# A change to a kernel

A Trainium2 kernel in Tile. Each change is traced through the code before it is run; then its result is given, and at the end why.

## The inputs

From the reference program:

~~~python
D_MODEL = 1024
BATCH = 1
SEQ = 256
DEPTH = 1
GRID_W = 64
CTX_LEN = 256
ATTN_WIDTH = 512
N_HEADS = 8
N_KV_HEADS = 2
HEAD_DIM = ATTN_WIDTH // N_HEADS
KV_REP = N_HEADS // N_KV_HEADS
KV_WIDTH = N_KV_HEADS * HEAD_DIM
CONV_WIDTH = D_MODEL - ATTN_WIDTH
CONV_HEADS = 8
CONV_K = 3
MIX_WIDTH = ATTN_WIDTH + CONV_WIDTH
IN_COLS = ATTN_WIDTH + 2 * KV_WIDTH + 3 * CONV_WIDTH
ROPE_THETA = 10000.0
ROPE_AXIS_DIM = HEAD_DIM // 2
ROPE_FREQS = ROPE_AXIS_DIM // 2
Q_BLOCK = 128
N_GROUPS = 4
EXPERTS_PER_GROUP = 8
N_EXPERTS = N_GROUPS * EXPERTS_PER_GROUP
TOP_K = 2
D_EXPERT = 768
MOE_BLOCK = 128
N_MOD = 6
EPS = 1e-6
N_META = 16
CHUNK = 128
PAD = CHUNK - N_META
RET_HEADS = 4
RET_DK = D_MODEL // RET_HEADS
RET_DV = 2 * RET_DK
SB_HEADS = D_MODEL // 64
SB_DH = 64
D_FF = -(-8 * D_MODEL // (3 * 256)) * 256
ROPE_BASE = 10000.0
NORM_EPS = 1e-6
GN_EPS = 1e-5
PROJ_WIDTH = sum(PROJ_SPLIT)
_drawn_inputs = setup_inputs
def setup_inputs(seed=0):
    out = dict(first_inputs(seed))
    for name, value in second_inputs(seed + 1).items():
        if name != "x":
            out[name + "_2"] = value
    return out
def setup_inputs(seed=0):
    import zlib
    import numpy as np
    out = dict(_drawn_inputs(seed))
    spreads = {}
    factors = {'norm1_g': 3.33,
     'q_norm_g': 8.0,
     'k_norm_g': 6.264,
     'attn_out_g': 4.248,
     'conv_out_g': 7.474,
     'norm2_g': 3.214,
     'norm_mix_post_2': 3.342,
     'norm_ffn_pre_2': 3.456,
     'norm_ffn_post_2': 4.617}
    for name, (base, spread) in spreads.items():
        noise = np.random.default_rng([zlib.crc32(name.encode()), seed]).standard_normal(out[name].shape)
        drawn = base * np.exp(spread * noise) if base else spread * noise
        out[name] = __import__('jax').numpy.asarray(drawn.astype(out[name].dtype))
    for name, factor in factors.items():
        out[name] = (out[name] * factor).astype(out[name].dtype)
    return out
~~~

## The kernel

This version passes the check below. Parts that the changes do not touch are left out, as marked.

~~~python
import math
from contextlib import ExitStack
import numpy as np
import concourse.bass as bass
import concourse.tile as tile
from concourse import mybir
from concourse._compat import with_exitstack
F32 = mybir.dt.float32
F32R = mybir.dt.float32r
BF = mybir.dt.bfloat16
AF = mybir.ActivationFunctionType
ALU = mybir.AluOpType
AX = mybir.AxisListType
PSUM = bass.MemoryType.PSUM
D = 1024
NE = 32
DE = 768
CAP = 32
EPS = 1e-6
GN_EPS = 1e-5
PIECE = 1024
RN = 3072
RB = 6
RB2 = 6
def weave(dense, steps, at=None):
    def cost(f):
        return getattr(f, "cost", 1.0)
    if at is None:
        sd, ss = sum(map(cost, dense)), sum(map(cost, steps))
        at, i, cd, cs = [], 0, cost(dense[0]), 0.0
        for st in steps:
            while i < len(dense) - 1 and cd / sd <= cs / ss:
                i += 1
                cd += cost(dense[i])
            at.append(i)
            cs += cost(st)
    j = 0
    while j < len(steps) and at[j] < 0:
        steps[j]()
        j += 1
    for i, d in enumerate(dense):
        d()
        while j < len(steps) and at[j] <= i:
            steps[j]()
            j += 1
    for st in steps[j:]:
        st()
def costs(c, f):
    f.cost = c
    return f
PK = {
# ... lines 52 to 58 stand in the diff
@with_exitstack
def block_pair_kernel(ctx: ExitStack, tc: tile.TileContext, A, out, dbg=None, stop=None):
    nc = tc.nc
    V, S, T, SP = nc.vector, nc.scalar, nc.tensor, nc.sync
    dbg = dbg or {}
    def dump(name, ap):
        if name in dbg:
            SP.dma_start(dbg[name], ap)
    const = ctx.enter_context(tc.tile_pool(name="const", bufs=1))
    mid_stack = ctx.enter_context(ExitStack())
    raw = ctx.enter_context(tc.tile_pool(name="raw", bufs=RB))
    hlp = [None, PIECE]
    PO = nc.gpsimd
    cnt = [0]
    def nm(s):
        cnt[0] += 1
        return f"{s}_{cnt[0]}"
    extra = {"pool": None, "n": 0}
    def raw_tile():
        pool = raw
        if extra["pool"]:
            pool = extra["pool"] if extra["n"] % (RB + RB2) >= RB else raw
            extra["n"] += 1
        return pool.tile([128, RN], F32, tag="raw", name=nm("raw"))
    def load_raw(src, n=RN):
        t = raw_tile()
        SP.dma_start(t[:, :n], src)
        return t[:, :n]
    def kview(ap, k):
        return ap.rearrange("p (k n) -> p k n", k=k)
    def split_w(ap, shape):
        n = int(np.prod(shape))
        h = hlp[0].tile([128, hlp[1]], F32R, tag="wh", name=nm("wh"))
# ... lines 92 to 95 left out
        S.activation(hv, ap, AF.Copy)
        V.tensor_sub(lv, ap, hv)
        return hv, lv
    def pk_load(name, pool, eng):
        n = sum(int(np.prod(sh)) for _, sh in PK[name])
        t = pool.tile([128, n], F32, tag=name, name=name, bufs=1)
        eng.dma_start(t, A[name])
        parts, o = {}, 0
        for p, sh in PK[name]:
            n = int(np.prod(sh))
            parts[p] = t[:, o:o + n] if len(sh) == 1 else kview(t[:, o:o + n], sh[0])
            o += n
        return parts
    def bcast_row(ap, n):
        return bass.AP(tensor=ap.tensor, offset=ap.offset, ap=[[0, 128], [1, n]])
    def rms_scale(pool, ss, m, n, P=128, eps=EPS):
        bf = 1 if m > 64 else 2
        v = pool.tile([P, m], F32, tag=f"rms_v{m}", name=nm("rv"), bufs=bf)
        r = pool.tile([P, m], F32, tag=f"rms_r{m}", name=nm("rr"), bufs=bf)
        t = pool.tile([P, m], F32, tag=f"rms_t{m}", name=nm("rt"), bufs=bf)
        V.tensor_scalar(v, ss, 1.0 / n, eps, op0=ALU.mult, op1=ALU.add)
        S.activation(t, v, AF.Ln)
        S.activation(r, t, AF.Exp, scale=-0.5)
        V.tensor_mul(t, r, r)
        V.tensor_mul(t, t, v)
        V.tensor_scalar(t, t, -0.5, 1.5, op0=ALU.mult, op1=ALU.add)
        V.tensor_mul(r, r, t)
        return r
    S.preload_act_table_set("natural_log_exp_and_others")
    pk = pk_load("pk_a", const, SP)
    ident, cc, n1g, bsel = pk["ident"], pk["cc"], pk["norm1_g"], pk["bsel"][:4]
    x_sb = const.tile([128, 2, D], F32, tag="x_sb", name="x_sb")
    mid = mid_stack.enter_context(tc.tile_pool(name="mid", bufs=1, side="right"))
# ... lines 129 to 134 stand in the diff
    with ExitStack() as p1:
        big = p1.enter_context(tc.tile_pool(name="big", bufs=1, side="right"))
        sm = p1.enter_context(tc.tile_pool(name="sm", bufs=2, side="right"))
        hlp[:] = [p1.enter_context(tc.tile_pool(name="hl1", bufs=2, side="right")), PIECE]
        pq = p1.enter_context(tc.tile_pool(name="pq", bufs=8, space=PSUM))
        def bank(shape):
            t = pq.tile([128, 512], F32, tag="pq", name=nm("pq"))
            v = t[:shape[0], :int(np.prod(shape[1:]))]
            return kview(v, shape[1]) if len(shape) == 3 else v
        sc = sm.tile([128, 8, 2], F32, tag="sc", name="sc")
        S.activation(sc, cc, AF.Exp, scale=-1.0)
        V.tensor_scalar(sc, sc, 1.0, None, op0=ALU.add)
        V.reciprocal(sc, sc)
        cst = sm.tile([128, 8, 32], F32, tag="cst", name="cst", bufs=1)
        V.memset(cst, 0.0)
        V.tensor_mul(cst[:, :, 0:2], sc, cc)
        x_raw = {}
        def load_tok(src, name, keep):
            for t in range(2):
                xt = keep[:, t, :]
                SP.dma_start(xt, src[t * 128:(t + 1) * 128, :])
                x_raw[name, t] = xt
        modp, bm = {}, {}
        hcs = [slice(0, 512), slice(512, 1024)]
        def bias_load(G, eng):
            bm[G] = sm.tile([4, 256], F32, tag="bmod", name=nm("bmod"))
            eng.dma_start(bm[G], A["b_mod"][:, G])
        bias_load(0, SP)
        load_tok(A["x"], "x", x_sb)
        pkb = pk_load("pk_b", sm, PO)
        def mod_unit(G, u):
            def f():
                if u == 0:
                    modp[G] = bank([128, 256])
                    if G:
                        bias_load(G, PO)
                po = modp[G]
                kn = min(3, 8 - 3 * u)
                rt = kview(load_raw(A["w_mod"][G][:, u * RN:u * RN + kn * 1024], kn * 1024), 4 * kn)
                if u == 0:
                    for c in range(4):
                        T.matmul(po[32 * c:32 * c + 32], bsel[:, c], bm[G], start=True, stop=False,
                                 tile_position=(0, 32 * c))
                for k in range(kn):
                    for c in range(4):
                        T.matmul(po[32 * c:32 * c + 32], cst[:, 3 * u + k], rt[:, 4 * k + c], start=False,
                                 stop=(3 * u + k == 7), tile_position=(0, 32 * c))
                if u == 2:
                    mr = sm.tile([128, 256], F32, tag="mrow", name=nm("mrow"))
                    V.tensor_copy(mr, po)
                    modp[G] = mr
            return costs(1.5, f)
        def mod_row(G, use):
            def f():
                for hf in range(2):
                    pb = bank([128, 512])
                    for c in range(2):
                        p = 32 * (2 * hf + c)
                        T.matmul(pb[:, c * 256:(c + 1) * 256], ident[:, p:p + 1].to_broadcast([128, 128]), modp[G],
# ... lines 194 to 199 stand in the diff
                xnT[name] = t8("T" + name)
            dst, xt = xnT[name], x_raw[name, t]
            xn = sm.tile([128, D], F32, tag="xn", name=nm("xn"), bufs=1)
            ss = sm.tile([128, 1], F32, tag="ss", name=nm("ss"))
            S.activation(xn, xt, AF.Square, accum_out=ss)
            r = rms_scale(sm, ss, 1, D)
            V.tensor_scalar(xn, xt, r, None, op0=ALU.mult)
            xv = xn.rearrange("p (q j) -> p j q", j=8)
            for g in range(2):
                pt = bank([128, 4, 128])
                for j in range(4):
                    T.transpose(pt[:, j], xv[:, 4 * g + j], ident)
                S.activation(dst[:, 4 * g:4 * g + 4, t * 128:(t + 1) * 128], pt, AF.Copy)
        norm_T("x", 0)
        norm_T("x", 1)
        def mod_cols(hf):
            pcol = bank([128, 2, 128])
            for jj in range(2):
                T.transpose(pcol[:, jj], modp[hf][:, jj * 128:(jj + 1) * 128], ident)
            cl = sm.tile([128, 2, 4, 2], F32, tag="cols", name=nm("cols"))
            pv = pcol.rearrange("p j (c m) -> p c j m", c=4)
            for i in range(2):
                for b in range(2):
                    V.tensor_copy(cl[:, 0, 2 * b:2 * b + 2, i], pv[:, b, :, i])
                    V.scalar_tensor_tensor(cl[:, 1, 2 * b:2 * b + 2, i], pv[:, 2 + b, :, i], 1.0,
                                           n1g[:, 4 * hf + 2 * b:4 * hf + 2 * b + 2], op0=ALU.add, op1=ALU.mult)
            return cl
        load_tok(A["ctx"], "c", c_raw)
        for u in range(3):
            mod_unit(0, u)()
        rt_q, rt_k = [sm.tile([128, 2, 2, 64], F32, tag=f"rt_{n}", name=f"rt_{n}", bufs=1) for n in "qk"]
        for i, tb in enumerate((rt_q, rt_k)):
            for j, src in enumerate((pkb["cosF"], pkb["sinS"])):
                V.tensor_mul(tb[:, j], src, pkb["qkg"][:, 2 * i + j, None, :].to_broadcast([128, 2, 64]))
# ... lines 234 to 236 left out
        AS = mid.tile([128, 2, D], F32, tag="AS", name="AS")
        A2b, sh2b = AS[:, 0], AS[:, 1]
        n2g = sm.tile([128, D], F32, tag="xn", name="n2g", bufs=1)
        def use_copy(dst):
            return lambda pb, cs: S.activation(dst()[:, cs], pb, AF.Copy)
        def use_scale(pb, cs):
            V.scalar_tensor_tensor(A2b[:, cs], pb, 1.0, n2g[:, cs], op0=ALU.add, op1=ALU.mult)
# ... lines 244 to 247 left out
        def modulate(k, name):
# ... lines 249 to 252 left out
            V.tensor_scalar(src, src, sc_, sh, op0=ALU.mult, op1=ALU.add)
            V.tensor_sub(hL[name][:, k], src, hH[name][:, k])
        qk_ps = [bank([128, 512]) for _ in range(2)]
        kv_ps = [bank([128, 256]) for _ in range(2)]
        kvc_ps = [bank([128, 256]) for _ in range(2)]
        for hf in range(2):
            rt = kview(load_raw(A["w_in"][0][:, hf * RN:(hf + 1) * RN]), 4)
# ... lines 260 to 262 left out
            ahead_w = [split_w(rt[:, k], (768,)) for k in range(1)]
            cols[hf] = mod_cols(hf)
            for k in range(4):
# ... lines 266 to 268 left out
                if k < 3:
                    ahead_w.append(split_w(rt[:, k + 1], (768,)))
# ... lines 271 to 285 left out
        ssq = sm.tile([128, 24], F32, tag="ssq", name="ssq")
        for t in range(2):
            S.activation(ks[:, t], kvc_ps[t][:, 0:128], AF.Copy)
            S.activation(ks[:, 2 + t], kv_ps[t][:, 0:128], AF.Copy)
            S.activation(vs[:, t], kvc_ps[t][:, 128:256], AF.Copy)
            S.activation(vs[:, 2 + t], kv_ps[t][:, 128:256], AF.Copy)
            S.activation(qs[:, t], qk_ps[t], AF.Copy)
        kv = ks.rearrange("p t (h d) -> p (t h) d", d=64)
        r24 = {}
        def k_sq():
            sqk = sm.tile([128, 512], F32, tag="ropt", name="sqk", bufs=1)
            S.activation(sqk, ks.rearrange("p t c -> p (t c)"), AF.Square)
            V.tensor_reduce(ssq[:, 16:24], sqk.rearrange("p (h d) -> p h d", d=64), axis=AX.X, op=ALU.add)
        def q_sq():
            for t in range(2):
                sqt = sm.tile([128, 512], F32, tag="ropt", name=nm("sqt"), bufs=1)
                S.activation(sqt, qs[:, t], AF.Square)
                V.tensor_reduce(ssq[:, 8 * t:8 * t + 8], sqt.rearrange("p (h d) -> p h d", d=64), axis=AX.X, op=ALU.add)
        def norms():
            r = rms_scale(sm, ssq, 24, 64)
            V.tensor_mul(kv, kv, r[:, 16:24, None].to_broadcast([128, 8, 64]))
            r24["q"] = sm.tile([128, 16], F32, tag="rq8", name="rq8", bufs=1)
            V.tensor_scalar(r24["q"], r[:, 0:16], 0.125, None, op0=ALU.mult)
            V.tensor_mul(kv[:, 0:4], kv[:, 0:4], pkb["qkg"][:, 2, None, :].to_broadcast([128, 4, 64]))
        def rope(xt, t, n, tb):
            tmp = sm.tile([128, 512], F32, tag="ropt", name=nm("ropt"), bufs=1)
            xv = xt.rearrange("p (h a s f) -> p h a s f", a=2, s=2, f=16)
# ... lines 313 to 315 left out
            for s in range(2):
                V.tensor_mul(tv[:, :, :, s], xv[:, :, :, 1 - s],
                             sv[:, None, :, s].to_broadcast([128, h, 2, 16]))
            xf = xt.rearrange("p (h d) -> p h d", d=64)
            V.tensor_mul(xf, xf, tb[:, 0, t, None, :].to_broadcast([128, h, 64]))
# ... lines 321 to 324 left out
        def k_T():
            pt = bank([128, 4, 128])
            for b in range(4):
                T.transpose(pt[:, b], ks[:, b], ident)
            S.activation(kview(kT, 4), pt, AF.Copy)
        def q_rope(t):
            return lambda: rope(qs[:, t], t, 512, rt_q)
        def q_T(t):
            def f():
                pt = bank([128, 4, 128])
                for b in range(4):
                    T.transpose(pt[:, b], qs[:, t, b * 128:(b + 1) * 128], ident)
                S.activation(qT[:, :, t * 128:(t + 1) * 128], pt, AF.Copy)
            return f
        cw, cog, aog, selh, selhT = (pkb[n] for n in ("conv_w", "conv_out_g", "attn_out_g", "selh", "selhT"))
        cv = big.tile([128, 4, 256], F32, tag="cv", name="cv")
        prs = {}
        vpad = sm.tile([128, 258], F32, tag="vpad", name="vpad", bufs=1)
        V.memset(vpad, 0.0)
        cvt = {}
        def conv_unit(ch, w3):
            def f():
# ... lines 347 to 350 left out
                po = bank([128, 256])
# ... lines 352 to 355 left out
                if w3 < 2:
                    sb = sm.tile([128, 256], F32, tag=f"cv{w3}", name=nm("cvs"), bufs=1)
                    S.activation(sb, po, AF.Copy)
# ... lines 359 to 362 left out
                y = sm.tile([128, 256], F32, tag="cvq", name=nm("cvy"), bufs=1)
                V.tensor_scalar(y, vpad[:, 0:256], cw[:, ch, 0:1], None, op0=ALU.mult)
                V.scalar_tensor_tensor(y, vpad[:, 1:257], cw[:, ch, 1:2], y, op0=ALU.mult, op1=ALU.add)
                V.scalar_tensor_tensor(y, vpad[:, 2:258], cw[:, ch, 2:3], y, op0=ALU.mult, op1=ALU.add)
                V.tensor_mul(cv[:, ch], gb_, y)
            return costs(2.6, f)
        mHL = {}
        def head_sq(src, name):
            prs[name] = bank([8, 256])
            for b in range(4):
                sq = sm.tile([128, 256], F32, tag="cvq", name=nm("cvq"), bufs=1)
                S.activation(sq, src[:, b], AF.Square)
                T.matmul(prs[name], selh[:, b], sq, start=(b == 0), stop=(b == 3))
        def head_r(name):
            prs[name] = rms_scale(sm, prs[name], 256, 1, P=8)
        def head_norm(src, name, g, b0, b):
# ... lines 379 to 382 left out
            pb = bank([128, 256])
            T.matmul(pb, selhT[:8, b], prs[name], start=True, stop=True)
            V.scalar_tensor_tensor(src[:, b], src[:, b], g[:, b:b + 1], pb, op0=ALU.mult, op1=ALU.mult)
            S.activation(mH[:, b0 + b], src[:, b], AF.Copy)
            V.tensor_sub(mL[:, b0 + b], src[:, b], mH[:, b0 + b])
        at = {}
        def sm_S(g, t, i):
            def f():
                gp = slice(g * 64, (g + 1) * 64)
                po = bank([128, 512])
                T.matmul(po, qT[gp, i, t * 128:(t + 1) * 128], kT[gp, :], start=True, stop=True)
                mx = sm.tile([128, 1], F32, tag="mx", name=nm("mx"), bufs=3)
                V.tensor_reduce(mx, po, axis=AX.X, op=ALU.max)
                rq = r24["q"][:, t * 8 + 2 * i + g:t * 8 + 2 * i + g + 1]
                V.tensor_scalar(mx, mx, rq, -1.0, op0=ALU.mult, op1=ALU.mult)
                Pt = sm.tile([128, 512], F32, tag="Pm", name=nm("Pm"), bufs=2)
                sm_ = sm.tile([128, 1], F32, tag="smx", name=nm("smx"), bufs=3)
                S.activation(Pt, po, AF.Exp, bias=mx, scale=rq, accum_out=sm_)
                V.reciprocal(sm_, sm_)
                V.tensor_scalar(Pt, Pt, sm_, None, op0=ALU.mult)
                at[g, t, i] = Pt
            return f
        def sm_T(g, t, i):
            def f():
# ... lines 407 to 409 left out
                pt = bank([128, 4, 128])
                for b in range(4):
                    T.transpose(pt[:, b], Pt[:, b * 128:(b + 1) * 128], ident)
                if i % 2:
                    S.activation(at[g, t][:, :, i], pt, AF.Copy)
                else:
                    V.tensor_copy(at[g, t][:, :, i], pt)
            return f
        def sm_V(t):
            def f():
                if "aT" not in at:
                    at["aT"] = big.tile([128, 4, 256], F32, tag="qs", name="aT")
                po = bank([128, 4, 128])
                for b in range(4):
                    for g in range(2):
                        gp = slice(g * 64, (g + 1) * 64)
                        T.matmul(po[gp], vs[:, b, gp], at[g, t][:, b], start=(b == 0), stop=(b == 3),
                                 tile_position=(0, 64 * g))
                S.activation(at["aT"][:, :, t * 128:(t + 1) * 128], po, AF.Copy)
            return f
        PO.dma_start(n2g, bcast_row(A["norm2_g"], D))
        gt1 = {}
        def gt1_tile():
            if not gt1:
                gt1["t"] = big.tile([128, D], F32, tag="Lx", name="gt1b")
            return gt1["t"]
        row_units = []
        for G, use in ((3, use_copy(lambda: sh2b)), (4, use_scale), (5, use_copy(lambda: gt2b))):
            row_units += [mod_unit(G, u) for u in range(3)] + [mod_row(G, use)]
        g1_units = [mod_unit(2, u) for u in range(3)] + [mod_row(2, use_copy(gt1_tile))]
        conv_units = [conv_unit(ch, w3) for ch in range(4) for w3 in range(3)]
        heads = [(g, t, i) for t in range(2) for g in range(2) for i in range(4)]
        steps = []
        for n, hd in enumerate(heads + [None, None]):
            if hd:
                steps.append(sm_S(*hd))
            if n >= 2:
                hp = heads[n - 2]
                steps.append(sm_T(*hp))
                if hp[0] == 1 and hp[2] == 3:
                    steps.append(sm_V(hp[1]))
        prep = [k_sq, q_sq, norms, k_rope, k_T, q_rope(0), q_T(0), q_rope(1), q_T(1)]
# ... lines 452 to 458 stand in the diff
        pss = [bank([128, 512]) for _ in range(4)]
        wo = {}
        def w_out_mm(kk, w_, t):
            tk = slice(t * 128, (t + 1) * 128)
            wh, wl = w_
            for a, w, st, sp in ((mHL["H"], wh, kk == 0, False), (mHL["H"], wl, False, False),
                                 (mHL["L"], wh, False, kk == 7)):
                for n in range(2):
                    T.matmul(pss[2 * t + n], a[:, (kk + 4) % 8, tk], w[:, n * 512:(n + 1) * 512], start=st, stop=sp)
        def x_new(t):
            for n in range(2):
                cs = hcs[n]
                tm = sm.tile([128, 512], F32, tag="ropt", name=nm("tm"), bufs=1)
                V.tensor_mul(tm, pss[2 * t + n], gt1b[:, cs])
                V.tensor_add(x_sb[:, t, cs], x_sb[:, t, cs], tm)
            sq = sm.tile([128, D], F32, tag="xn", name=nm("sq"), bufs=1)
            S.activation(sq, x_sb[:, t], AF.Square, accum_out=ss2[:, t:t + 1])
        def w_out(kk):
            def f():
                if kk % 3 == 0:
                    kn = min(3, 8 - kk)
                    wo["t"] = kview(load_raw(A["w_out"][:, kk * 1024:(kk + kn) * 1024], kn * 1024), kn)
                w = split_w(wo["t"][:, kk % 3], (1024,))
                for t in range(2):
                    if kk == 6:
                        wo["w"] = w
                    elif kk == 7:
                        w_out_mm(6, wo["w"], t)
                        w_out_mm(7, w, t)
                        x_new(t)
                    else:
                        w_out_mm(kk, w, t)
            return f
        weave([w_out(kk) for kk in range(8)],
              [lambda: head_sq(at["aT"], "a"), lambda: head_r("a")] +
              [lambda b=b: head_norm(at["aT"], "a", aog, 0, b) for b in range(4)], [-1, 0, 1, 1, 2, 2])
        dump("xnew", x_sb)
    s0 = ctx.enter_context(tc.tile_pool(name="s0", bufs=1))
    def rows_load(*names):
        t = s0.tile([128, 2, D], F32, tag="rows", name=nm("rows"))
        for i, n in enumerate(names):
            PO.dma_start(t[:, i], bcast_row(A[n], D))
        return [t[:, i] for i in range(len(names))]
    moe_stack = ctx.enter_context(ExitStack())
    mo = moe_stack.enter_context(tc.tile_pool(name="mo", bufs=1))
    ps = moe_stack.enter_context(tc.tile_pool(name="ps", bufs=1, space=PSUM))
    def ps_(shape, n, bufs):
        t = ps.tile([128, n], F32, tag=f"ps{n}", name=nm("ps"), bufs=bufs)
        v = t[:shape[0], :int(np.prod(shape[1:]))]
        return kview(v, shape[1]) if len(shape) == 3 else v
    def ps1(shape):
        return ps_(shape, 512, 4)
    def ps2(shape):
        return ps_(shape, 1024, 2)
    W = mo.tile([128, 2, NE], F32, tag="W", name="W")
# ... lines 514 to 550 stand in the diff
            return ap[:, :, None].to_broadcast([128, 2, n])
        def first_max(vals, n, name, mx):
            V.tensor_reduce(mx, vals, axis=AX.X, op=ALU.max)
            eq = small([2, n], name + "q")
            for t in range(2):
                V.scalar_tensor_tensor(eq[:, t], vals[:, t], mx[:, t:t + 1], rev[:, 8 - n:], op0=ALU.is_ge, op1=ALU.mult)
            m2 = small([2], name + "m")
            V.tensor_reduce(m2, eq, axis=AX.X, op=ALU.max)
            oh = small([2, n], name + "o")
            V.tensor_tensor(oh, eq, bc(m2, n), op=ALU.is_equal)
            return oh
        gl = lg[:, :, 0:4]
        gm = small([2], "gm")
        ohg = first_max(gl, 4, "g", gm)
        ge = small([2, 4], "ge")
        V.tensor_sub(ge, gl, bc(gm, 4))
        S.activation(ge, ge, AF.Exp)
        gw = small([2], "gw")
        V.tensor_reduce(gw, ge, axis=AX.X, op=ALU.add)
        V.reciprocal(gw, gw)
        el4 = small([2, 4, 8], "el4")
        V.tensor_mul(el4, lg[:, :, 4:36].rearrange("p t (g j) -> p t g j", g=4),
                     ohg[:, :, :, None].to_broadcast([128, 2, 4, 8]))
        el = small([2, 8], "el")
        V.tensor_reduce(el, el4.rearrange("p t g j -> p t j g"), axis=AX.X, op=ALU.add)
        m1, m2 = small([2], "m1"), small([2], "m2")
        oh1 = first_max(el, 8, "a", m1)
        el2 = small([2, 8], "el2")
        V.scalar_tensor_tensor(el2, oh1, -3.0e38, el, op0=ALU.mult, op1=ALU.add)
        oh2 = first_max(el2, 8, "b", m2)
        p2 = small([2], "p2")
# ... lines 582 to 584 left out
        V.tensor_scalar(w1, p2, 1.0, None, op0=ALU.add)
# ... lines 586 to 593 left out
        gb = ohg[:, :, :, None].to_broadcast([128, 2, 4, 8])
        SEL = small([2, NE], "SEL")
        SELb = small([2, NE], "SELb", BF)
        V.tensor_mul(SEL.rearrange("p t (g j) -> p t g j", g=4), gb, wk[:, :, None, :].to_broadcast([128, 2, 4, 8]))
        V.tensor_copy(SELb, SEL)
        V.tensor_mul(W.rearrange("p t (g j) -> p t g j", g=4), gb, wj[:, :, None, :].to_broadcast([128, 2, 4, 8]))
        rp = ps1([128, 3, NE])
        T.matmul(rp[:, 0], tri, SELb[:, 0], start=True, stop=True)
        T.matmul(rp[:, 1], oneb, SELb[:, 0], start=True, stop=False)
        T.matmul(rp[:, 1], tri, SELb[:, 1], start=False, stop=True)
# ... lines 604 to 610 left out
        V.scalar_tensor_tensor(W_over, rank, float(CAP), W, op0=ALU.is_ge, op1=ALU.mult)
        V.scalar_tensor_tensor(rk2, SEL, -4096.0, rank, op0=ALU.mult, op1=ALU.add)
    dump("W", W)
# ... lines 614 to 617 left out
    def gather(q):
        P = mw.tile([128, 2, 4, CAP], F32, tag="P", name=nm("P"))
        PW = mw.tile([128, 2, 4, CAP], F32, tag="PW", name=nm("PW"))
        qs_ = slice(4 * q, 4 * q + 4)
        for t in range(2):
            V.tensor_tensor(P[:, t], iom[:, None, :].to_broadcast([128, 4, CAP]),
                            rk2[:, t, qs_, None].to_broadcast([128, 4, CAP]), op=ALU.is_equal)
            V.tensor_tensor(PW[:, t], P[:, t], W[:, t, qs_, None].to_broadcast([128, 4, CAP]), op=ALU.mult)
        px = ps2([128, 8, 128])
        for j in range(8):
            for t in range(2):
                xv = hx2[:, t].rearrange("p (q j) -> p j q", j=8)
                T.matmul(px[:, j], xv[:, j], P[:, t].rearrange("p e s -> p (e s)"), start=(t == 0), stop=(t == 1))
        X = Xs[:, q % 2]
        S.activation(X[:, 0:4], px[:, 0:4], AF.Copy)
        V.tensor_copy(X[:, 4:8], px[:, 4:8])
        pw = ps1([128, 2, 128])
        for t in range(2):
            T.transpose(pw[:, t], PW[:, t].rearrange("p e s -> p (e s)"), ident)
        PWT = mw.tile([128, 2, 128], F32, tag="PWT", name=nm("PWT"), bufs=2)
        S.activation(PWT, pw, AF.Copy)
# ... lines 639 to 653 left out
    def turn(h):
        hv = h.rearrange("p (q b) -> p b q", b=3)
        pt = ps1([128, 3, 128])
        for b in range(3):
            T.transpose(pt[:, b], hv[:, b], ident)
        hT = mw.tile([128, 3, 128], F32, tag="hT", name=nm("hT"), bufs=2)
        S.activation(hT, pt, AF.Copy)
# ... lines 661 to 674 left out
    def scatter(PWT, Y):
        for t in range(2):
            po = ps2([128, 2, 512])
            for n in range(2):
                T.matmul(po[:, n], PWT[:, t], Y[:, n * 512:(n + 1) * 512], start=True, stop=True)
            V.tensor_add(x_sb[:, t], x_sb[:, t], po.rearrange("p n f -> p (n f)"))
# ... lines 681 to 693 left out
    def over_capacity():
        xT = kview(raw_tile()[:, :2048], 8)
        for t in range(2):
            xv = hx2[:, t].rearrange("p (q j) -> p j q", j=8)
            pt = ps2([128, 8, 128])
            for j in range(8):
                T.transpose(pt[:, j], xv[:, j], ident)
            V.tensor_copy(xT[:, :, t * 128:(t + 1) * 128], pt)
# ... lines 702 to 705 left out
        with tc.For_i(0, NE, 1) as e:
            V.tensor_copy(wc[:, :, None], W_over[:, :, bass.ds(e, 1)])
            py = [ps2([128, 2, 512]) for _ in range(2)]
            for b in range(6):
                pg = []
                for w, wt in (("w_gate", wts[0]), ("w_up", wts[1])):
# ... lines 712 to 715 left out
                    for k in range(8):
                        T.matmul(po, wv[:, k], xT[:, k], start=(k == 0), stop=(k == 7))
# ... lines 718 to 725 left out
            for t in range(2):
                V.scalar_tensor_tensor(tm, py[t].rearrange("p n f -> p (n f)"), wc[:, t:t + 1], gt2b,
                                       op0=ALU.mult, op1=ALU.mult)
                V.tensor_add(x_sb[:, t], x_sb[:, t], tm)
    row_a, row_b = rows_load("final_g", "norm_mix_pre_2")
    pkd = pk_load("pk_d", s0, PO)
    Ys = mid.tile([128, 2, D], F32, tag="AS", name="Ys")
    groups = {0: gather(0)}
    hTs, sg, h = {}, None, None
    def out_unit(e):
        q = e // 4
        expert_out(hTs[e // 2], e, Ys[:, q % 2])
        if e % 4 == 3:
            scatter(groups.pop(q)[1], Ys[:, q % 2])
            if q == NQ // 2 - 1:
# ... lines 741 to 743 left out
                with tc.If(top > CAP):
# ... lines 745 to 760 left out
    dump("xmoe", x_sb)
# ... lines 762 to 764 left out
    s2 = ctx.enter_context(tc.tile_pool(name="s2", bufs=1, reuse_waits="tile"))
# ... lines 766 to 777 left out
    def s2_small(m, P=128):
        return s2.tile([128, m], F32, tag=f"s{m}", name=nm("s"), bufs=4)[:P]
    def to_T(xn, P, c0):
        for g in range(2):
            pt = pp([128, 4, P])
            for j in range(4):
                jj = 4 * g + j
                T.transpose(pt[:, j], xn[:P, jj * 128:(jj + 1) * 128], ident[:P, :P])
            js = slice(4 * g, 4 * g + 4)
            S.activation(hT[:, js, c0:c0 + P], pt, AF.Copy)
            V.tensor_sub(hTl[:, js, c0:c0 + P], pt, hT[:, js, c0:c0 + P])
# ... lines 789 to 793 left out
    V.scalar_tensor_tensor(junk[:16], meta[:16], rm, row_b[:16], op0=ALU.mult, op1=ALU.mult)
# ... lines 795 to 797 left out
    for t in range(2):
        xt = x_sb[:, t]
# ... lines 800 to 806 left out
        r2 = rms_scale(s2, sa, 1, D)
        V.tensor_mul(r2, r2, r1)
        xn = s2.tile([128, D], F32, tag="junk", name=nm("xn"), bufs=2)
        V.scalar_tensor_tensor(xn, xt, r2, row_b, op0=ALU.mult, op1=ALU.mult)
        to_T(xn, 128, 16 + 128 * t)
        V.tensor_scalar(xt, xt, r1, None, op0=ALU.mult)
    dump("fb", x_sb)
    def proj_T(blk, x0, n, K=8, act=None, po=None):
        aH, aL = act if act else (hT, hTl)
        wh, wl = split_w(blk, (K, 128))
# ... lines 817 to 848 left out
        S.activation(dst, src, AF.Exp, scale=-1.0)
        S.activation(dst, dst, AF.Ln, bias=1.0)
        S.activation(dst, dst, AF.Exp, scale=-1.0)
    yret = s0.tile([128, 8, 256], F32, tag="rows", name="yret")
    ysb = s2.tile([128, 8, 256], F32, tag="ysb", name="ysb")
    with ExitStack() as rs:
        rp = rs.enter_context(tc.tile_pool(name="rp", bufs=1, reuse_waits="tile"))
# ... lines 856 to 859 left out
        for dst, src in ((tr_, junk[:, 0:128]), (mb, junk[:, 128:256]), (trm, junk[:, 256:384]), (idr, ident)):
            V.tensor_copy(dst, src)
        V.tensor_scalar(none, ident, 0.0, -1.0, op0=ALU.mult, op1=ALU.add)
        nhead = rp.tile([128, 224], F32R, tag="nhead", name="nhead")
        V.tensor_scalar(nhead, cosr[:, 0:224], 0.0, None, op0=ALU.mult)
        V.tensor_copy(nhead[:, 96:128], none[:, 0:32])
        def rot(pa, pb, c0, n, o):
            c, s_ = cosr[:, c0:c0 + n], sinr[:, c0:c0 + n]
            for i, (f0, f1, op) in enumerate(((c, s_, ALU.subtract), (s_, c, ALU.add))):
                tt = rp.tile([128, 544], F32, tag="rt", name=nm("rt"))
                t1, t2 = tt[:, 0:272], tt[:, 272:544]
                V.tensor_mul(t1[:, :n], pa, f0)
                V.tensor_mul(t2[:, :n], pb, f1)
                V.tensor_tensor(o[:, i, :n], t1[:, :n], t2[:, :n], op=op)
        def ret_units(h):
# ... lines 875 to 900 left out
            def v(i, part):
                def f():
# ... lines 903 to 906 left out
                    if part:
                        cs = slice(i * 256, (i + 1) * 256)
                        for t in range(2):
                            S.activation(R["vt"][:, t, cs], po[t], AF.Copy)
# ... lines 911 to 936 left out
            def av(t):
                def f():
# ... lines 939 to 949 left out
                    V.tensor_scalar(y, py, mv[:, 0:1], r, op0=ALU.subtract, op1=ALU.mult)
# ... lines 951 to 953 left out
            def tr(t):
                def f():
# ... lines 956 to 958 left out
                    pt = pp([128, 4, 128])
                    for b in range(4):
                        T.transpose(pt[:, b], R["y", t][:, b * 128:(b + 1) * 128], ident)
                    ts_ = slice(t * 128, (t + 1) * 128)
                    S.activation(R["yH"][:, :, ts_], pt, AF.Copy)
                    V.tensor_sub(R["yL"][:, :, ts_], pt, R["yH"][:, :, ts_])
                return f
            def ro(cb):
                def f():
                    if cb % 4 == 0:
                        R["ro"] = kview(load_raw(A["w_ret_out_2"][h, cb // 4], 2048), 4)
                    c0 = (cb % 4) * 128
                    po = proj_T(R["ro"][:, :, c0:c0 + 128], 0, 256, K=4, act=(R["yH"], R["yL"]))
                    if h == 0:
                        S.activation(yret[:, cb], po, AF.Copy)
# ... lines 974 to 976 left out
            dense = [q0, q1, k0, k1, v(0, 0), v(0, 1), v(1, 0), v(1, 1), g(0, 0), g(0, 1), g(1, 0), g(1, 1)]
            return dense, [scores, av(0), av(1), tr(0), tr(1)], [ro(c) for c in range(8)]
        def log_sig(z, w, ss):
# ... lines 980 to 985 left out
            V.scalar_tensor_tensor(sp_, z, 0.0, t, op0=ALU.max, op1=ALU.add)
            V.tensor_sub(e, z, sp_)
            S.activation(sh, sp_, AF.Copy)
            V.tensor_sub(sl, sp_, sh)
            return (sh, sl), e
        def sb_units(g):
# ... lines 992 to 998 left out
            def q(b):
                def f():
                    if b == 0:
                        R["q"] = rp.tile([128, 2, 256], F32, tag="q", name=nm("sq"), bufs=2)
                    S.activation(R["q"][:, b, 0:256], proj_T(tile_(0)[:, :, b * 128:b * 128 + 128], 16, 256),
                                 AF.Copy, scale=0.125)
                return f
            def k(b):
                def f():
# ... lines 1008 to 1010 left out
                    S.activation(R["k"][:, b], proj_T(blk, 0, 272), AF.Copy)
                return f
            def v(part):
                def f():
# ... lines 1015 to 1018 left out
                    if part:
# ... lines 1020 to 1022 left out
                        for t in range(2):
                            S.activation(vt[:, t, 0:256], po[t], AF.Copy)
# ... lines 1025 to 1031 left out
            def zm():
# ... lines 1033 to 1037 left out
                R["sm"], R["em"] = log_sig(z, w, rp.tile([128, 544], F32R, tag="rt", name=nm("zs")))
            def zm2():
                R["am"] = pp([128, 256])
                for s_ in R["sm"]:
                    T.matmul(R["am"], trm, s_, start=(s_ is R["sm"][0]), stop=False)
# ... lines 1043 to 1083 left out
            def pm_():
# ... lines 1085 to 1089 left out
                for b in range(2):
                    S.activation(yH[:, b], R["y"][b], AF.Copy)
                    V.tensor_sub(yL[:, b], R["y"][b], yH[:, b])
                R["yH"], R["yL"] = yH, yL
            def ro(cb):
                def f():
                    if cb == 0:
                        R["ro"] = kview(load_raw(A["w_sb_out_2"][g], 2048), 2)
                    po = proj_T(R["ro"][:, :, cb * 128:(cb + 1) * 128], 0, 256, K=2, act=(R["yH"], R["yL"]))
                    if g == 0:
                        S.activation(ysb[:, cb], po, AF.Copy)
# ... lines 1101 to 1103 left out
            dense = [q(0), q(1), k(0), k(1), v(0), v(1)]
            attn = [zm, z(0), zm2, z(1), suf(0), z(2), suf(1), pv(0), z(3), suf(2), suf(3), sm_, pv(1), pm_]
            return dense, attn, [ro(c) for c in range(8)]
# ... lines 1107 to 1137 left out
        held = []
# ... lines 1139 to 1158 left out
    def add_normed(po, rg, t):
# ... lines 1160 to 1166 left out
        for n in range(2):
            cs = slice(n * 512, (n + 1) * 512)
            V.scalar_tensor_tensor(tm[:, cs], po[n], r, rg[:, cs], op0=ALU.mult, op1=ALU.mult)
            V.tensor_add(x_sb[:, t, cs], x_sb[:, t, cs], tm[:, cs])
    NF = 22
    with ExitStack() as rs:
# ... lines 1173 to 1175 left out
        for cb in range(8):
            V.tensor_add(yret[:, cb], yret[:, cb], ysb[:, cb])
            S.activation(mH[:, cb], yret[:, cb], AF.Copy)
            V.tensor_sub(mL[:, cb], yret[:, cb], mH[:, cb])
        row_a, row_b = rows_load("norm_mix_post_2", "norm_ffn_pre_2")
        def mixed(po, t):
            add_normed(po, row_a, t)
            sa = s2_small(1)
            junk = sumsq(x_sb[:, t], 128, sa)
            r = rms_scale(s2, sa, 1, D)
            V.scalar_tensor_tensor(junk, x_sb[:, t], r, row_b, op0=ALU.mult, op1=ALU.mult)
# ... lines 1187 to 1189 left out
    dump("h2", x_sb)
    row_a, = rows_load("norm_ffn_post_2")
    with ExitStack() as rs:
# ... lines 1193 to 1202 left out
        for fb in range(NF):
# ... lines 1204 to 1207 left out
            S.activation(fH[:, fb], sg, AF.Copy)
# ... lines 1209 to 1212 left out
        def finish(po, t):
            add_normed(po, row_a, t)
            for n in range(2):
                cs = slice(n * 512, (n + 1) * 512)
                SP.dma_start(out[t * 128:(t + 1) * 128, cs], x_sb[:, t, cs])
        tok_out(loads, NF, fH, fL, 0, 3, finish)
def pack(inputs):
    g = {k: np.asarray(v) for k, v in inputs.items()}
    f = np.float32
    P = {}
    P["x"] = g["x"].reshape(256, D)
    P["ctx"] = g["ctx"].reshape(256, D)
    P["cc"] = np.stack([g["c"].reshape(128, 8), g["c_ctx"].reshape(128, 8)], -1)
    wm = g["w_mod"].reshape(128, 8, 6, D)
    bm = g["b_mod"].reshape(6, D)
    perm = (np.arange(128)[None, :] * 8 + np.arange(8)[:, None]).reshape(-1)
    wm = np.concatenate([wm[:, :, :2][..., perm], wm[:, :, 2:]], 2)
    bm = np.concatenate([bm[:2][:, perm], bm[2:]], 0)
    def halves(w):
        w = w.reshape(w.shape[:-2] + (6, 4, 256))
        first = [np.concatenate([w[..., 0, 2 * i:2 * i + 2, :], w[..., 1, 2 * i:2 * i + 2, :]], -2) for i in range(2)]
        return np.stack(first + [w[..., i, :, :] for i in range(2, 6)], -3)
    P["w_mod"] = halves(wm).transpose(2, 0, 1, 3, 4).reshape(6, 128, 8192)
    P["b_mod"] = halves(bm).transpose(1, 0, 2)
    P["norm1_g"] = g["norm1_g"].reshape(128, 8)
    wi = g["w_in"].reshape(128, 8, 2304)
    hp = [0, 4, 1, 5, 2, 6, 3, 7]
    wq = wi[:, :, :512].reshape(128, 8, 8, 64)[:, :, hp].reshape(128, 8, 512)
    c0 = np.concatenate([wq, wi[:, :, 512:768]], 2)
    cvw = wi[:, :, 768:].reshape(128, 8, 3, 4, 128).transpose(3, 0, 1, 2, 4).reshape(4, 128, RN)
    P["w_in"] = c0.reshape(1, 128, 6144)
    P["w_conv"] = cvw
    sw = np.arange(64).reshape(2, 2, 16)[:, ::-1].reshape(64)
    qg, kg = g["q_norm_g"].reshape(64), g["k_norm_g"].reshape(64)
    P["qkg"] = np.tile(np.stack([qg, qg[sw], kg, kg[sw]]), (128, 1, 1))
    P["conv_w"] = g["conv_w"].reshape(3, 4, 128).transpose(2, 1, 0)
    P["conv_out_g"] = g["conv_out_g"].reshape(4, 128).T
    P["attn_out_g"] = g["attn_out_g"].reshape(2, 4, 64).transpose(0, 2, 1).reshape(128, 4)
    wo = g["w_out"].reshape(2, 2, 4, 64, D)
# ... lines 1252 to 1258 stand in the diff
    for n in ("final_g", "norm_mix_post_2", "norm_ffn_post_2", "norm_mix_pre_2", "norm_ffn_pre_2"):
        P[n] = g[n].reshape(D)
    P["meta_tokens_2"] = g["meta_tokens_2"].reshape(16, D)
    def blocks(w):
        K, n = w.shape[1], w.shape[2] // 128
        return np.concatenate([w[:, :, i * 128:min(i + 3, n) * 128].reshape(128, -1) for i in range(0, n, 3)], 1)
    w2 = g["w_in_2"].reshape(8, 128, 11264).transpose(1, 0, 2)
    rq, rk, rv, rg, sq, sk, sv, ga, gb = np.split(w2, np.cumsum([1024, 1024, 2048, 2048, 1024, 1024, 1024, 1024]), axis=2)
    wr = []
    for h in range(4):
        q_, k_ = rq[:, :, h * 256:h * 256 + 256], rk[:, :, h * 256:h * 256 + 256]
        v_, g_ = rv[:, :, h * 512:h * 512 + 512], rg[:, :, h * 512:h * 512 + 512]
        parts = [np.concatenate([q_, k_[:, :, :128]], 2), np.concatenate([k_[:, :, 128:], v_[:, :, :256]], 2),
                 v_[:, :, 256:], g_[:, :, :256], g_[:, :, 256:]]
        wr.append(np.concatenate([p.reshape(128, -1) for p in parts], 1))
    P["w_ret"] = np.stack(wr)
    ws = []
    for i in range(4):
        s_ = slice(i * 256, (i + 1) * 256)
        parts = [np.concatenate([sq[:, :, s_], sk[:, :, s_][:, :, :128]], 2),
                 np.concatenate([sk[:, :, s_][:, :, 128:], sv[:, :, s_]], 2)]
        ws.append(np.concatenate([p.reshape(128, -1) for p in parts], 1))
    P["w_sb"] = np.stack(ws)
    P["w_gates"] = blocks(np.concatenate([ga, gb], 2))
    P["w_ret_out_2"] = g["w_ret_out_2"].reshape(4, 4, 128, 2, 512).transpose(0, 3, 2, 1, 4).reshape(4, 2, 128, 2048)
    P["w_sb_out_2"] = g["w_sb_out_2"].reshape(4, 2, 128, D).transpose(0, 2, 1, 3).reshape(4, 128, 2048)
    P["w_out_2"] = g["w_out_2"].reshape(8, 128, D).transpose(1, 0, 2).reshape(128, 8192)
    wf = g["w_ffn_in_2"].reshape(8, 128, 2, 22, 128).transpose(1, 0, 3, 2, 4).reshape(128, 8, 5632)
    P["w_ffn_in_2"] = blocks(wf)
    P["w_ffn_out_2"] = g["w_ffn_out_2"].reshape(22, 128, D).transpose(1, 0, 2).reshape(128, 22 * D)
# ... lines 1289 to 1292 left out
    lg = np.log1p(-(2.0 ** (-5.0 - np.arange(4, dtype=np.float64))))
    pos = np.arange(272)
    df = pos[None, :] - pos[:, None]
    dec = np.where(df >= 0, np.exp(lg[:, None, None] * np.maximum(df, 0)), 0.0) / 16.0
    dec = dec.astype(f)[:, :, 16:]
    P["dx"] = np.concatenate([dec[:, 16:144], dec[:, 144:272, 128:]], 2).transpose(1, 0, 2)
# ... lines 1299 to 1301 left out
    lm = np.zeros((128, 128), f)
# ... lines 1303 to 1305 left out
    P["rev8"] = np.tile(np.arange(8, 0, -1, dtype=f), (128, 1))
    P["iota_m"] = np.tile(np.arange(CAP, dtype=f) - f(4096), (128, 1))
    P["tri_lt"] = np.triu(np.ones((128, 128), f), 1)
    P["ident"] = np.eye(128, dtype=f)
    bs = np.zeros((4, 4, 32), f)
# ... lines 1311 to 1322 left out
    sh = np.zeros((128, 4, 8), f)
# ... lines 1324 to 1328 left out
    for name, parts in PK.items():
        cols = []
        for p, sh in parts:
            c = np.zeros((128,) + sh, f)
            c[:P[p].shape[0]] = P[p]
            cols.append(c.reshape(128, -1))
        P[name] = np.concatenate(cols, 1)
# ... lines 1336 to 1352 left out
~~~

## The check

Each version is built for the chip and then run in the instruction-level simulator with its race detector on. The run must end, and the outputs must be finite and agree with the reference within bounds. A version can fail by a data race, a semaphore race, a deadlock, NaN or inf, wrong values, a read of memory that it has not written, or a refusal by the build. The simulator fills memory that was never written with NaN and refuses most reads of bytes that still belong to an earlier tile. Tile gives a tile its slot at its first write; tiles of one tag take their slots in the order in which the code first writes them, while other ready work may be reordered; a deadlock over slots is found when the kernel is built.

## Change 1, to the kernel above

~~~diff
--- before.py
+++ after.py
@@ -52,7 +52,7 @@
     "pk_a": (("ident", (128,)), ("cc", (8, 2)), ("norm1_g", (8,)), ("bsel", (4, 32))),
     "pk_b": (("conv_w", (4, 3)), ("conv_out_g", (4,)), ("attn_out_g", (4,)), ("selh", (4, 8)), ("selhT", (4, 128)),
              ("cosF", (2, 64)), ("sinS", (2, 64)), ("qkg", (4, 64))),
-    "pk_c": (("w_rt", (8, 64)), ("rev8", (8,)), ("iota_m", (CAP,)), ("tri_lt", (128,))),
+    "pk_c": (("w_rt", (8, 64)), ("rev8", (8,)), ("iota_m", (CAP,)), ("tri_lt", (128,)), ("norm2_c", (8,))),
     "pk_d": (("cosr", (272,)), ("sinr", (272,))),
     "pk_e": (("ntri", (128,)), ("mbias", (128,)), ("ntri_m", (128,))),
 }
@@ -129,6 +129,8 @@
     c_raw = mid.tile([128, 2, D], F32, tag="AS", name="c_raw")
     gt2b = mid.tile([128, D], F32, tag="gt2b", name="gt2b")
     pkc = pk_load("pk_c", mid, PO)
+    wr, rev, iom = pkc["w_rt"], pkc["rev8"], pkc["iota_m"]
+    brow = mid.tile([128, 36], F32, tag="brow", name="brow")
     ss2 = mid.tile([128, 2], F32, tag="ss2", name="ss2")
     def t8(name):
         return mid.tile([128, 8, 256], F32, tag="T8", name=name, bufs=2)
@@ -194,6 +196,23 @@
                                  start=True, stop=True)
                     use(pb, hcs[hf])
             return costs(1.8, f)
+        def mod_col(G):
+            pt = bank([128, 2, 128])
+            for jj in range(2):
+                T.transpose(pt[:, jj], modp[G][:, jj * 128:(jj + 1) * 128], ident)
+            return pt.rearrange("p j (c m) -> p c j m", c=4)[:, :, :, 0]
+        cols2 = sm.tile([128, 2, 8], F32, tag="cols2", name="cols2", bufs=1)
+        def shift_col():
+            V.tensor_copy(cols2[:, 0].rearrange("p (c j) -> p c j", c=4), mod_col(3))
+        def scale_col():
+            V.scalar_tensor_tensor(cols2[:, 1].rearrange("p (c j) -> p c j", c=4), mod_col(4), 1.0,
+                                   pkc["norm2_c"].rearrange("p (c j) -> p c j", c=4), op0=ALU.add, op1=ALU.mult)
+        def router_prep():
+            pb = bank([128, 64])
+            for j in range(8):
+                T.matmul(pb, cols2[:, 0, j:j + 1].to_broadcast([128, 128]), wr[:, j], start=(j == 0), stop=(j == 7))
+            V.tensor_copy(brow, pb[:, 0:36])
+            V.tensor_mul(wr, wr, cols2[:, 1, :, None].to_broadcast([128, 8, 64]))
         xnT = {}
         def norm_T(name, t):
             if t == 0:
@@ -452,7 +471,7 @@
         dense = []
         for i, c in enumerate(conv_units):
             dense += [c] + row_units[i:i + 1]
-        dense += [lambda: head_sq(cv, "c"), g1_units[0], lambda: head_r("c"), g1_units[1]]
+        dense += [lambda: head_sq(cv, "c"), shift_col, scale_col, g1_units[0], lambda: head_r("c"), g1_units[1], router_prep]
         dense += [lambda b=b: head_norm(cv, "c", cog, 4, b) for b in range(4)] + g1_units[2:]
         weave(dense, prep + steps)
         gt1b = gt1["t"]
@@ -514,37 +533,32 @@
     W_over = mo.tile([128, 2, NE], F32, tag="W_over", name="W_over")
     cmax = mo.tile([128, 1], mybir.dt.int32, tag="cmax", name="cmax")
     rk2 = mo.tile([128, 2, NE], F32, tag="rk2", name="rk2")
-    iom = pkc["iota_m"]
     hx2 = t8("hx2").rearrange("p a b -> p (a b)").rearrange("p (t d) -> p t d", t=2)
     with ExitStack() as rs:
         ro = rs.enter_context(tc.tile_pool(name="ro", bufs=1, side="right"))
-        wr, rev, trif = pkc["w_rt"], pkc["rev8"], pkc["tri_lt"]
         tri = ro.tile([128, 128], BF, tag="tri", name="tri")
-        V.tensor_copy(tri, trif)
+        V.tensor_copy(tri, pkc["tri_lt"])
         oneb = ro.tile([128, 128], BF, tag="oneb", name="oneb")
         V.memset(oneb, 1.0)
-        hx2T = ro.tile([128, 8, 256], F32, tag="hx2T", name="hx2T")
+        xT = ro.tile([128, 8, 256], F32, tag="xT", name="xT")
         lgp = [ps1([64, 128]) for _ in range(2)]
         lp = ps1([128, 2, 64])
         lgT = ro.tile([64, 2, 128], F32, tag="lgT", name="lgT")
         lg = ro.tile([128, 2, 36], F32, tag="lg", name="lg")
         for t in range(2):
+            pt = ps2([128, 8, 128])
+            for j in range(8):
+                T.transpose(pt[:, j], x_sb[:, t, j * 128:(j + 1) * 128], ident)
+            S.activation(xT[:, 0:4, t * 128:(t + 1) * 128], pt[:, 0:4], AF.Copy)
+            V.tensor_copy(xT[:, 4:8, t * 128:(t + 1) * 128], pt[:, 4:8])
+            for j in range(8):
+                T.matmul(lgp[t], wr[:, j], xT[:, j, t * 128:(t + 1) * 128], start=(j == 0), stop=(j == 7))
             r2 = rms_scale(ro, ss2[:, t:t + 1], 1, D)
             V.scalar_tensor_tensor(hx2[:, t], x_sb[:, t], r2, A2b, op0=ALU.mult, op1=ALU.mult)
             V.tensor_add(hx2[:, t], hx2[:, t], sh2b)
-            xv = hx2[:, t].rearrange("p (q j) -> p j q", j=8)
-            pt = ps2([128, 8, 128])
-            for j in range(8):
-                T.transpose(pt[:, j], xv[:, j], ident)
-            for g in range(2):
-                (S.activation if g else V.tensor_copy)(hx2T[:, 4 * g:4 * g + 4, t * 128:(t + 1) * 128],
-                                                       pt[:, 4 * g:4 * g + 4], *([AF.Copy] if g else []))
-            for j in range(8):
-                T.matmul(lgp[t], wr[:, j], hx2T[:, j, t * 128:(t + 1) * 128], start=(j == 0), stop=(j == 7))
             V.tensor_copy(lgT[:, t], lgp[t])
             T.transpose(lp[:, t], lgT[:, t], ident[:64, :64])
-            V.tensor_copy(lg[:, t], lp[:, t, 0:36])
-        dump("hx2", hx2)
+            V.scalar_tensor_tensor(lg[:, t], lp[:, t, 0:36], r2, brow, op0=ALU.mult, op1=ALU.add)
         def small(shape, name, dt=F32):
             return ro.tile([128] + shape, dt, tag=name, name=name)
         def bc(ap, n):
@@ -1252,7 +1266,9 @@
     wo = np.stack([wo[1].reshape(4, 128, D), wo[0].transpose(1, 0, 2, 3).reshape(4, 128, D)])
     P["w_out"] = wo.reshape(8, 128, D).transpose(1, 0, 2).reshape(128, 8192)
     P["norm2_g"] = g["norm2_g"].reshape(D)
-    P["w_rt"] = np.concatenate([g["w_group"].reshape(128, 8, 4), g["w_router"].reshape(128, 8, 32), np.zeros((128, 8, 28), f)], 2)
+    rt = np.concatenate([g["w_group"].reshape(8, 128, 4), g["w_router"].reshape(8, 128, 32), np.zeros((8, 128, 28), f)], 2)
+    P["w_rt"] = rt.transpose(1, 0, 2)
+    P["norm2_c"] = g["norm2_g"].reshape(8, 128).T
     P["w_gate"] = g["w_gate"].reshape(NE, D, DE)
     P["w_up"] = g["w_up"].reshape(NE, D, DE)
     P["w_down"] = g["w_down"].reshape(NE, DE, D)
~~~

### Trace

1. Hunks, in order.
- `PK`: `pk_c` gains `norm2_c`, 8 floats per partition.
- `mid`: `wr, rev, iom` are named early, and a new tile `brow` [128, 36] is added.
- Phase 1 closures: `mod_col`, `shift_col`, `scale_col` and `router_prep`, with tile `cols2` [128, 2, 8] in `sm` at `bufs=1`. `mod_col` and `router_prep` each take a `pq` bank and `mod_col` reads `modp[3]` and `modp[4]`.
- `dense`: `shift_col, scale_col` go in after `head_sq(cv, "c")`, and `router_prep` after `g1_units[1]`.
- Router: `x_sb` is transposed into `xT` instead of `hx2` into `hx2T`. Logits become `lp * r2 + brow`.
- `pack`: `w_rt` is laid out as (8, 128) transposed, and `norm2_c` is packed.

2. Packing. `rt.transpose(1, 0, 2)` gives partition p, chunk j the model row j*128+p. The new transposes take `x_sb[:, t, j * 128:(j + 1) * 128]`, so xT[p, j] holds the same row. `norm2_c` is `reshape(8, 128).T`, again element j*128+p. `PK` lists it with shape (8,), the packing loop covers it, and `pk_load` slices it by name. The three layouts agree.

3. Column extraction. `modp[G]` after the third unit is a [128, 256] SBUF row tile, with block c at partitions 32c to 32c+31. For G of 2 or more, `halves` keeps `w[..., i, :, :]`, so block c, column jj*128+p is channel c*256+jj*128+p. A transpose of half jj puts p on partitions and 32c+m on columns. The view `[:, :, :, 0]` takes m=0, the column of `c` (`P["cc"]` stacks c first). Flattening (c j) gives index 2c+jj, which is the chunk j of step 2. The values would be right.

4. Algebra. The old logits are (x*r2*A2 + sh2) times w. The new ones are r2*(x times (A2*w)) + sh2 times w. `router_prep` computes `brow` from `wr` unscaled, then scales `wr` in place by `cols2[:, 1]`, a write after a read that Tile's access history orders. The router follows in code. `scale_col` forms (1 + scale)*norm2. This holds.

5. Operands. `scale_col` has one PSUM input (the transpose view) and one SBUF input. `lg` takes `lp` from PSUM, `r2` as pointer scalar and `brow` from SBUF, so there is one PSUM tensor input each, as the Trainium skill's PSUM page asks. `router_prep` writes 64 columns of one bank with one start flag and one stop flag, a single group. All start at partition 0. GpSimd only issues the `pk_c` load. Legal.

6. Lifetime of `modp[3]`: which slot holds it, and does it still hold it when `shift_col` reads? The writer is
`mr = sm.tile([128, 256], F32, tag="mrow", name=nm("mrow"))` with `V.tensor_copy(mr, po)` at u == 2. The pool is `tc.tile_pool(name="sm", bufs=2, ...)`, so tag `mrow` has two slots. First writes in code order are G = 0, 1 (used by `mod_cols` in phase one), then the groups in `row_units`: 3, 4, 5, and last 2 in `g1_units`.

`dense` is built by `dense += [c] + row_units[i:i + 1]` over 12 conv units. `row_units` has 3*(3+1) = 12 entries, so all are consumed:
- i=0..3: units (3,0), (3,1), (3,2), row 3;
- i=4..7: (4,0), (4,1), (4,2), row 4;
- i=8..11: (5,0), (5,1), (5,2), row 5.

Only after i=11 come `head_sq`, `shift_col` and `scale_col`. `weave` keeps the dense order and only inserts steps between.

7. Slots by hand. G=0 and G=1 occupy the two slots and their last printed readers, the `mod_cols` transposes, precede. G=3 takes one slot at i=2 and G=4 the other at i=6. At i=10, `mod_unit(5, 2)` must first-write a third tile of the tag. Previously tile 3's last reader was `mod_row(3, ...)` at i=3, so its slot was free. Now tile 3 has a later accessor, the transposes in `mod_col(3)`, and tile 4 one in `mod_col(4)`. A tile's release depends on all of its accessors, so neither slot is released until those transposes have run.

8. Can the scheduler run those transposes ahead of the copy for G=5? They depend on tile 3, which is ready, but they write `pt = bank([128, 2, 128])`, a tile of tag `pq`. Tiles of one tag are first written in code order. Earlier in code order on `pq` stand the banks of row 5 at i=11: `mod_row` does `pb = bank([128, 512])` and its matmul has `modp[G]` as an operand, here tile 5. That first write needs `V.tensor_copy(mr, po)` for G=5.

9. The chain closes:
- the copy into mrow tile 5 waits for a slot, held by tiles 3 and 4;
- tile 3's release waits for the `mod_col(3)` transposes, and tile 4's for the `mod_col(4)` transposes;
- those transposes write `pq` tiles that may only be first-written after row 5's `pb`;
- row 5's `pb` is written by a matmul that reads tile 5.

The eight `pq` banks do not help: the obstacle is the order of first writes, not a shortage of banks. The banks of `head_sq(cv, "c")` and of any woven step do not break the chain either. The finding is a cycle over slots.

10. Could it become a stale read instead? That would need tile 5 to be written over tile 3 before `shift_col` reads. The release depends on every accessor traced, so the overwrite is held back.

11. Remaining places. `modp[2]` is written at `g1_units[2]`, after `scale_col`, so tile 4 would be free by then. `cols2` is written by `shift_col` and `scale_col` before `router_prep` reads. `brow` and `wr` lie in `mid`, and `AS` and `T8` uses are unchanged. `xT` is the same size as `hx2T`. Growth is under 300 bytes per partition (32 for `norm2_c`, 144 for `brow`, and 64 for `cols2` before padding); the total cannot be formed from the printed lines.

12. Weighing. Values, layouts and operand rules hold. The one fault is the `mrow` cycle. It follows from the printed order for every schedule and is met when slots are assigned, before any simulation. The forecast is a deadlock found at build time, with the third `mrow` tile waiting on readers placed behind it.

Verdict before the run: it deadlocks (chance of passing: 4 in 100).

### Result

The version deadlocked.

~~~text
DeadlockException: Deadlock detected!
Tile mrow_207_1345 (needed by I-1346, InstTensorCopy from kernel.py::186) is waiting for a slot of tag 'mrow' of pool 'sm' (bufs=2); all of that tag's slots are held by mrow_154_1067, mrow_98_789.
Tile raw_328_2028 (needed by I-2029, InstDMACopy from kernel.py::85) is waiting for a slot of tag 'raw' of pool 'raw' (bufs=6); all of that tag's slots are held by raw_237_1456, raw_246_1500, raw_260_1576, raw_275_1630, raw_289_1710, raw_296_1760.
Tile wh_285_1684 (needed by I-1686, InstActivation from kernel.py::96) is waiting for a slot of tag 'wh' of pool 'hl1' (bufs=2); all of that tag's slots are held by wh_276_1632, wh_281_1658.
Tile cvq_225_1420 (needed by I-1421, InstActivation from kernel.py::393) is waiting for a slot of tag 'cvq' of pool 'sm' (bufs=1); all of that tag's slots are held by cvq_224_1417.
If the tiles on a line above must be live at the same time, raise bufs= for their tag or give some of them another tag.
  line 1365, in kernel: with tile.TileContext(nc) as tc:
~~~

## Trying a fix

Step 9 found it: `mrow_207`, the G=5 copy at `kernel.py::186`, waits for `mrow_98` (G=3) and `mrow_154` (G=4), held for `shift_col` and `scale_col`. Each must read directly after its own `mod_row`; raising `bufs` would cost SBUF.

~~~diff
--- before.py
+++ after.py
@@ -471,6 +471,6 @@
         dense = []
         for i, c in enumerate(conv_units):
-            dense += [c] + row_units[i:i + 1]
-        dense += [lambda: head_sq(cv, "c"), shift_col, scale_col, g1_units[0], lambda: head_r("c"), g1_units[1], router_prep]
+            dense += [c] + row_units[i:i + 1] + {3: [shift_col], 7: [scale_col]}.get(i, [])
+        dense += [lambda: head_sq(cv, "c"), g1_units[0], lambda: head_r("c"), g1_units[1], router_prep]
         dense += [lambda b=b: head_norm(cv, "c", cog, 4, b) for b in range(4)] + g1_units[2:]
         weave(dense, prep + steps)
~~~

The G=3 tile is last read after i=3 and the G=4 tile after i=7, both before the G=5 copy at i=10. All 12 `row_units` still run, and no tile or byte is added. The moved `pq` banks depend only on finished rows. The remaining risks are a second fault hidden by the failed build, or expert choices flipped by the rounding of the new router logits. Both look small. Chance of passing: 89 in 100.

The patched version passed the check.

The run confirms the reordering on the simulator, though the patched version was not run on a chip. The patch cures the fault for the check and gives up no part of the change; no hunk was run alone. "Each must read directly after its own `mod_row`" is too strong: by the code, `shift_col` anywhere after `mod_unit(3, 2)` and before `mod_unit(5, 2)` frees the needed slot, and `scale_col` need only come after `mod_unit(4, 2)` and before `router_prep`. "depend only on finished rows" omits the earlier `pq` first writes.

## Why change 1 failed

A slot is freed only after every accessor of its tile, and tiles of one tag are first written in code order. The first half comes from how Tile releases a tile, the second from the stated rules of the check. Before the change, the row of G=3 had its last reader in `mod_row(3, ...)`, well before the G=5 tile needed a slot, so two slots were enough. The change put a further reader of each of the G=3 and G=4 tiles behind the row of G=5.

On a chip. The build stops while the instructions are being ordered, so no program exists and nothing reaches a chip.

The trace in hindsight. The forecast was right, and for the reported cause. Steps 6 to 9 decided it. The result settles the wait on `mrow`; the `pq` leg stays an inference, since no `pq` line is printed. Step 11's sum recounts to 32 + 144 + 64 = 240 bytes, under 300. Step 7's word that G=0 and G=1 are last read by the `mod_cols` transposes rests on the printed lines only, with some lines left out. The patched version, which changes only the order in `dense`, supports steps 2 to 5.

To carry over. When a change adds a late reader to a tile of a rotating tag, list that tag's later first writes up to the reader and check that a slot is released before each, following bank tags that force order too.
